# A change to a kernel

A Trainium2 kernel in Tile for eight cores. Each change is traced through the code before it is run; then its result is given, and at the end why.

## The inputs

From the reference program:

~~~python
D_MODEL = 2048
BATCH = 1
SEQ = 256
DEPTH = 1
HEAD_DIM = 128
N_HEADS = D_MODEL // HEAD_DIM
N_HEADS_SB = N_HEADS // 2
N_HEADS_DIL = N_HEADS - N_HEADS_SB
D_SB = N_HEADS_SB * HEAD_DIM
D_DIL = N_HEADS_DIL * HEAD_DIM
QKV_WIDTH = 3 * (D_SB + D_DIL)
DILATED_BRANCHES = ((128, 1), (512, 4), (2048, 16))
QUERY_BLOCK = 128
D_FF = 5504
CONV_WIDTH = 3
ROPE_THETA = 10000.0
RMS_EPS = 1e-6
kernel_name = 'hybrid_stickbreaking_dilated_convffn_layer'
_drawn_inputs = setup_float32
def setup_float32(seed: int = 0) -> dict:
    key = jax.random.key(0)
    ks = jax.random.split(key, 16)
    f32 = jnp.float32
    def gain(k, n):
        return 1.0 + 0.05 * jax.random.normal(k, (DEPTH, n), f32)
    return {
        'x': jax.random.normal(ks[0], (BATCH, SEQ, D_MODEL), f32),
        'pre_mix_gain': gain(ks[1], D_MODEL),
        'post_mix_gain': gain(ks[2], D_MODEL),
        'pre_ffn_gain': gain(ks[3], D_MODEL),
        'post_ffn_gain': gain(ks[4], D_MODEL),
        'w_in': jax.random.normal(ks[5], (DEPTH, D_MODEL, QKV_WIDTH), f32) * D_MODEL ** -0.5,
        'sb_out_gain': gain(ks[6], D_SB),
        'dil_out_gain': gain(ks[7], D_DIL),
        'w_out': jax.random.normal(ks[8], (DEPTH, D_SB + D_DIL, D_MODEL), f32) * (D_SB + D_DIL) ** -0.5,
        'w_up': jax.random.normal(ks[9], (DEPTH, D_MODEL, 2 * D_FF), f32) * D_MODEL ** -0.5,
        'conv_w': jax.random.normal(ks[10], (DEPTH, CONV_WIDTH, 2 * D_FF), f32) * CONV_WIDTH ** -0.5,
        'conv_b': 0.02 * jax.random.normal(ks[11], (DEPTH, 2 * D_FF), f32),
        'w_down': jax.random.normal(ks[12], (DEPTH, D_FF, D_MODEL), f32) * D_FF ** -0.5,
    }
def setup_float32(seed=0):
    import zlib
    import numpy as np
    out = dict(_drawn_inputs(seed))
    spreads = {}
    factors = {'conv_b': 3.435}
    for name, (base, spread) in spreads.items():
        noise = np.random.default_rng([zlib.crc32(name.encode()), seed]).standard_normal(out[name].shape)
        drawn = base * np.exp(spread * noise) if base else spread * noise
        out[name] = __import__('jax').numpy.asarray(drawn.astype(out[name].dtype))
    for name, factor in factors.items():
        out[name] = (out[name] * factor).astype(out[name].dtype)
    return out
def setup_inputs():
    return {k: jnp.asarray(v).astype(jnp.bfloat16) for k, v in setup_float32(0).items()}
~~~

## The kernel

This version passes the check below.

~~~python
import math
import numpy as np
import concourse.bass as bass
from concourse import mybir
BF = mybir.dt.bfloat16
F32 = mybir.dt.float32
I32 = mybir.dt.int32
ACT = mybir.ActivationFunctionType
ALU = mybir.AluOpType
AX = mybir.AxisListType
D = 2048
FF = 5504
FL = FF // 8
EPS = 1e-6
NEG = -1e30
CORES = ("core_a", "core_b", "hbm")
def input_shard_spec():
    return {
        "w_out": (None, None, CORES),
        "w_down": (None, None, CORES),
    }
def _bf16(a):
    import ml_dtypes
    return np.asarray(a, dtype=np.float32).astype(ml_dtypes.bfloat16)
def _constants():
    i = np.arange(128)
    kk, qq = i[:, None], i[None, :]
    def dil_count(d):
        ok = d >= 0
        return (ok & (d <= 128)).astype(int) + (ok & (d % 4 == 0)) + (ok & (d % 16 == 0))
    hi = np.zeros((2, 128, 2, 128), np.float32)
    lo = np.zeros((2, 128, 2, 128), np.float32)
    for b, d in enumerate([qq + 128 - kk, qq - kk]):
        hi[0, :, b] = np.where(d > 0, 0.0, NEG)
        c = dil_count(d)
        lg = np.where(c > 0, np.log(np.maximum(c, 1)), NEG).astype(np.float32)
        h = _bf16(lg).astype(np.float32)
        hi[1, :, b] = h
        lo[1, :, b] = np.where(c > 0, lg - h, 0.0)
    tri = np.where(kk >= qq, -1.0, 0.0)
    ones = np.ones((128, 1), np.float32)
    inv = 10000.0 ** (-np.arange(0, 128, 2, dtype=np.float32) / np.float32(128))
    ang = np.arange(256, dtype=np.float32)[None, :] * inv.astype(np.float32)[:, None]
    cos = np.concatenate([np.cos(ang), np.cos(ang)], 0)
    sin = np.concatenate([np.sin(ang), np.sin(ang)], 0)
    rot = np.zeros((128, 128), np.float32)
    for d in range(64):
        rot[d + 64, d] = -1.0
        rot[d, d + 64] = 1.0
    s = 128.0 ** -0.25
    per = []
    for t in range(2):
        sb, dl = float(t == 0), float(t == 1)
        per.append(np.concatenate([
            (cos if t else np.ones_like(cos)) * s, (sin if t else np.zeros_like(sin)) * s, rot, ones * sb, ones * dl, ones, ones,
            hi[t].reshape(128, 256), lo[t].reshape(128, 256), tri * sb,
        ], 1))
    per = np.stack([per[r // 4] for r in range(8)])
    for r in range(8):
        per[r, :, 642] = r % 2 == 0
        per[r, :, 643] = r % 2
    return _bf16(per), _bf16(np.eye(128))
def kernel(tc, ins, outs):
    nc = tc.nc
    out = outs[0]
    per_np, eye_np = _constants()
    per_d = nc.inline_tensor(per_np, name="per_core_tables")
    eye_d = nc.inline_tensor(eye_np, name="eye_table")
    WP = per_np.shape[2]
    sp, dve, act, pe, pool = nc.sync, nc.vector, nc.scalar, nc.tensor, nc.gpsimd
    from contextlib import ExitStack
    with ExitStack() as st:
        sb = st.enter_context(tc.sbuf_pool(name="sb", bufs=1))
        ps = st.enter_context(tc.psum_pool(name="ps", bufs=1))
        def T(shape, dt, name, tag=None):
            return sb.tile(shape, dt, name=name, **({"tag": tag} if tag else {}))
        def PS(shape, dt, name, bank):
            return ps.tile(shape, dt, name=name, tag=f"bank{bank}")
        HV = range(2)
        og = [T([128, 2, 8, 128], BF, f"og{h}") for h in HV]
        mg = [[T([128, 8, 128], BF, f"mg{h}{c}") for c in HV] for h in HV]
        sg1 = [T([8, 128], F32, f"sga{h}") for h in HV]
        sg2 = [T([8, 128], F32, f"sgb{h}") for h in HV]
        yg = [[T([128, 8, 256], BF, f"yg{h}{p}") for p in range(3)] for h in HV]
        fg = [T([128, 8, 256], BF, f"fg{h}") for h in HV]
        tg = [T([128, 8, 2], F32, f"tg{h}") for h in HV]
        xg = [b[:].rearrange("p i r t -> p (i r t)").rearrange("p (r c) -> p r c", r=8) for b in og]
        shared_bufs = og + mg[0] + mg[1] + sg1 + sg2 + yg[0] + yg[1] + fg + tg
        cc = st.enter_context(tc.collective(
            replica_groups=[list(range(8))], shared_outs=[b[:] for b in shared_bufs], sems=len(shared_bufs) + 6))
        sems = iter(cc.sems)
        def gather(dst, mine, rows=False):
            dst = dst[:]
            s = next(sems)
            inc = cc.remote_dma_broadcast_einops(dst, mine, remote_sem=s,
                                                 repeat="R p f -> S (R p) f" if rows else "R p f -> S p R f")
            trigger = cc.last_trigger
            cc.wait_inc(s, inc, acquire=[dst])
            return trigger
        eye = T([128, 128], BF, "eye")
        rowsA = T([40, 128], BF, "rowsA")
        act.dma_start(out=eye[:], in_=eye_d[:, :])
        act.dma_start(out=rowsA[0:16, :], in_=ins["pre_mix_gain"].rearrange("o (k p) -> (o k) p", p=128))
        act.dma_start(out=rowsA[16:32, :], in_=ins["pre_ffn_gain"].rearrange("o (k p) -> (o k) p", p=128))
        act.preload_act_table_set("natural_log_exp_and_others")
        x = ins["x"][0]
        xs = T([128, 2, 2048], BF, "xs", tag="xs")
        for c in range(4):
            sp.dma_start(out=xs[:, :, c * 512:(c + 1) * 512], in_=x.rearrange("(h p) c -> p h c", p=128)[:, :, c * 512:(c + 1) * 512])
        pid = sp.partition_id()
        c256 = pid * 256
        w_in = ins["w_in"][0].rearrange("(k p) c -> p k c", p=128)
        woff = (pid % 4) * 256 + (pid // 4) * 3072
        hoff = (pid % 4) * 256
        win = [T([128, 4, 3, 256], BF, f"win{k}", tag=f"w{k}") for k in range(4)]
        def load_win(kc, g):
            return sp.dma_start(out=win[kc][:, :, g, :], in_=w_in[:, kc * 4:kc * 4 + 4, bass.ds(woff + g * 1024, 256)])
        tab = T([128, WP], BF, "tab")
        per_r = per_d[bass.ds(pid, 1), :, :].rearrange("o p w -> (o p) w")
        for kc in range(4):
            for g in range(2):
                load_win(kc, g)
        sp.dma_start(out=tab[:, 0:644], in_=per_r[:, 0:644])
        load_win(0, 2)
        sp.dma_start(out=tab[:, 644:], in_=per_r[:, 644:])
        bulk = [load_win(kc, 2) for kc in range(1, 4)]
        for row, name, off in ((32, "post_mix_gain", c256), (34, "pre_ffn_gain", c256), (36, "sb_out_gain", hoff), (38, "dil_out_gain", hoff)):
            sp.dma_start(out=rowsA[row:row + 2, :], in_=ins[name][:, bass.ds(off, 256)].rearrange("o (k p) -> (o k) p", p=128))
        xo = T([128, 2, 256], BF, "xo")
        bulk.append(sp.dma_start(out=xo[:], in_=x.rearrange("(h p) c -> p h c", p=128)[:, :, bass.ds(c256, 256)]))
        def sync_after(i, j, why):
            tc.add_manual_dep(i.ins, j.ins.name, mybir.DependencyInfo(mybir.DependencyClass.Sync, mybir.DependencyReason.DATA), reason=why)
        def paced(depth=5, **kw):
            i = sp.dma_start(**kw)
            if len(bulk) >= depth:
                sync_after(i, bulk[-depth], "pace bulk loads")
            bulk.append(i)
            return i
        wo = T([128, 16, 256], BF, "wo", tag="xs")
        w_o = ins["w_out"][0].rearrange("(k p) c -> p k c", p=128)
        for i in range(4):
            paced(out=wo[:, i * 4:i * 4 + 4], in_=w_o[:, i * 4:i * 4 + 4])
        g3b = T([128, 256], BF, "g3b")
        sp.dma_start(out=g3b[:], in_=ins["post_ffn_gain"][:, bass.ds(c256, 256)].to_broadcast([128, 256]))
        rowsB = T([8, FL], BF, "rowsB")
        cw, cb = ins["conv_w"][0], ins["conv_b"]
        fo = pid * FL
        for g in range(2):
            o = fo + g * FF
            sp.dma_start(out=rowsB[g * 4:g * 4 + 3, :], in_=cw[:, bass.ds(o, FL)])
            sp.dma_start(out=rowsB[g * 4 + 3:g * 4 + 4, :], in_=cb[:, bass.ds(o, FL)])
        w_up = ins["w_up"][0].rearrange("(k p) c -> p k c", p=128)
        wuA = [T([128, 8, 752], BF, f"wuA{i}") for i in range(2)]
        wuB = [T([128, 8, 624], BF, f"wuB{i}") for i in range(2)]
        w_up_loads = []
        for grp in (((wuA, 0, 0, 0, 320), (wuB, 0, 1, 0, 256)), ((wuB, 256, 0, 320, 688),), ((wuA, 320, 1, 256, 688),)):
            for i in range(2):
                for dst, o, g, a, b in grp:
                    for k0 in range(0, 8, 2):
                        w_up_loads.append(paced(out=dst[i][:, k0:k0 + 2, o:o + b - a], in_=w_up[:, i * 8 + k0:i * 8 + k0 + 2, bass.ds(fo + g * FF + a, b - a)]))
        wdt = [T([128, 12, 256], BF, f"wd{i}", tag=f"w{i}") for i in range(4)]
        w_dn = ins["w_down"][0].rearrange("(r f) c -> f r c", r=8)
        tiles = [(0, 128), (128, 256), (320, 448), (448, 576), (576, 688), (256, 320)]
        for j in range(6):
            a, b = tiles[j]
            if j == 5:
                for r in range(2):
                    paced(depth=2, out=wdt[3][r * 64:r * 64 + 64, 4:8, :], in_=w_dn[a:b, r:8:2])
                break
            for r in range(0, 8, 4):
                i, e = divmod(j * 8 + r, 12)
                paced(depth=2, out=wdt[i][0:b - a, e:e + 4, :], in_=w_dn[a:b, r:r + 4])
        def wup(k, g, j):
            a, b = tiles[j]
            if j == 5:
                return wuA[k // 8][:, k % 8, 256:384]
            if g == 0:
                return wuA[k // 8][:, k % 8, a:b] if b <= 320 else wuB[k // 8][:, k % 8, a - 64:b - 64]
            return wuB[k // 8][:, k % 8, a:b] if b <= 256 else wuA[k // 8][:, k % 8, a + 64:b + 64]
        cosT, sinT, rotm, flags = tab[:, 0:256], tab[:, 256:512], tab[:, 512:640], tab[:, 640:644]
        m_hi, m_lo, tri = tab[:, 644:900], tab[:, 900:1156], tab[:, 1156:1284]
        E = mybir.EngineType
        st.enter_context(tc.manual_schedule(engines={E.PE, E.DVE, E.Activation, E.Pool}))
        warm = T([128, 512], BF, "warm")
        dve.memset(warm[:], 0.0)
        eyef = T([128, 128], F32, "eyef")
        ones256 = T([128, 256], BF, "ones256")
        pool.memset(ones256[:], 1.0)
        epsc = T([128, 1], F32, "epsc")
        pool.memset(epsc[:], EPS)
        onesm = T([128, 128], BF, "onesm")
        pool.memset(onesm[:], 1.0 / 128.0)
        ones8 = T([8, 128], F32, "ones8")
        pool.memset(ones8[:], 1.0 / D)
        usA = [T([128, 2, 130], F32, f"usA{j}") for j in range(6)]
        for j in range(6):
            pool.memset(usA[j][:, :, 0:2], 0.0)
        ys = [[T([128, 2, 128], BF, f"ys{h}{p}") for p in range(3)] for h in HV]
        for h in HV:
            pool.memset(ys[h][2][:], 0.0)
        pool.tensor_copy(eyef[:], eye[:])
        def keep_warm(n, bank):
            w = PS([128, 512], F32, "wps", bank)
            for _ in range(n):
                pe.matmul(w[:], lhsT=warm[:, 0:128], rhs=warm[:], start=True, stop=True)
        keep_warm(7, 3)
        gA = T([128, 40], F32, "gA")
        hT = T([128, 16, 256], BF, "hT", tag="hT")
        x2T = T([128, 16, 256], BF, "x2T", tag="x2T")
        sxp = T([128, 2, 4], F32, "sxp")
        junk = T([128, 512], BF, "junk")
        qk = [PS([128, 4, 128], F32, f"qk{h}", h) for h in HV]
        ptx = []
        def x2_chunk(q, kks=range(4)):
            for kk in kks:
                k = q * 4 + kk
                if q in (0, 3):
                    act.activation(x2T[:, k, :], ptx[q][:, kk, :], ACT.Copy, scale=gA[:, 16 + k:17 + k])
                else:
                    dve.tensor_scalar(out=x2T[:, k, :], in0=ptx[q][:, kk, :], scalar1=gA[:, 16 + k:17 + k], scalar2=None, op0=ALU.mult)
        for q in range(4):
            ptx.append(PS([128, 4, 256], BF, f"ptx{q}", 4 + q))
            for h in HV:
                for kk in range(4):
                    k = q * 4 + kk
                    pe.transpose(ptx[q][:, kk, h * 128:(h + 1) * 128], xs[:, h, k * 128:(k + 1) * 128], eye[:])
            if q == 0:
                pt = PS([128, 32], BF, "ptA", 2)
                pe.transpose(pt[:], rowsA[0:32, :], eye[0:32, 0:32])
                dve.tensor_copy(gA[:, 0:32], pt[:])
            for h in HV:
                act.activation(junk[:], xs[:, h, q * 512:(q + 1) * 512], ACT.Square, accum_out=sxp[:, h, q:q + 1])
            for kk in range(4):
                k = q * 4 + kk
                dve.tensor_scalar(out=hT[:, k, :], in0=ptx[q][:, kk, :], scalar1=gA[:, k:k + 1], scalar2=None, op0=ALU.mult)
        x2_chunk(0)
        def qk_mm(h, ks, gs=(0, 1)):
            for k in ks:
                for n in range(4):
                    i, g = divmod(n, 2)
                    if g not in gs:
                        continue
                    pe.matmul(qk[h][:, n, :], lhsT=win[k // 4][:, k % 4, g, i * 128:(i + 1) * 128], rhs=hT[:, k, h * 128:(h + 1) * 128],
                              start=(k == 0 and n == 0), stop=(k == 15 and n == 3))
        def v_mm(h, ks):
            for k in ks:
                pe.matmul(vp[h][:], lhsT=hT[:, k, h * 128:(h + 1) * 128], rhs=win[k // 4][:, k % 4, 2, :],
                          start=(k == 0), stop=(k == 15))
        sx = T([128, 2], F32, "sx")
        dve.reduce_sum(out=sx[:], in_=sxp[:], axis=AX.X)
        def rsqrt_mean(dst, src, tmp):
            act.activation(tmp, src, ACT.Ln, scale=1.0 / D, bias=epsc[:])
            return act.activation(dst, tmp, ACT.Exp, scale=-0.5)
        sxb = T([128, 256], F32, "sxb")
        r0b = T([128, 256], BF, "r0b")
        cosr = T([128, 256], BF, "cosr")
        sinr = T([128, 256], BF, "sinr")
        f32t = T([128, 256], F32, "f32t")
        keep_warm(3, 3)
        qk_mm(0, range(0, 4))
        qk_mm(1, range(0, 2))
        qk_mm(0, range(4, 8))
        spx = PS([128, 256], F32, "spx", 3)
        for h in HV:
            pe.matmul(spx[:, h * 128:(h + 1) * 128], lhsT=sx[:, h:h + 1].to_broadcast([128, 128]), rhs=eyef[:], start=True, stop=True)
        rsqrt_mean(r0b[:], spx[:], f32t[:])
        r0 = T([128, 2], F32, "r0")
        r0t = T([128, 2], F32, "r0t")
        qk_mm(0, range(8, 12))
        x2_chunk(1)
        x2_chunk(2)
        for g in range(2):
            qk_mm(0, range(12, 16), (g,))
        def each(name, shape, dt, tag=None):
            return [T(shape, dt, f"{name}{h}", tag=tag and f"{tag}{h}") for h in HV]
        q0, t1, t2 = each("q0_", [128, 4, 128], BF, "gl"), each("t1_", [128, 4, 128], BF, "ta"), each("t2_", [128, 4, 128], BF, "tb")
        qr = [T([128, 4, 128], BF, f"qr{h}") for h in HV]
        za, spl, P = ([T([128, 2, 1 + h, 128], dt, f"{n}{h}", tag=f"{n}{h}") for h in HV] for n, dt in (("za", F32), ("spl", BF), ("P", BF)))
        mx, dg, sq = each("mx", [128, 2], F32), each("dgm", [128, 2, 128], BF), each("sq", [128, 2, 2, 128], BF, "sq")
        d2, oT, vs = each("d2_", [128, 2, 128], F32), each("oT", [128, 2, 128], BF), each("vs", [128, 256], BF)
        TS = [slice(h * 128, (h + 1) * 128) for h in HV]
        isf = T([128, 4], F32, "isf")
        nall, ndil, dones, sones = (T([128, 128], BF, n) for n in ("nall", "ndil", "dones", "sones"))
        def bc(ap, n, at=1):
            shape = list(ap.shape)
            shape.insert(at, n)
            return ap.unsqueeze(at).to_broadcast(shape)
        def rope_a(h):
            act.activation(q0[h][:], qk[h][:], ACT.Copy)
            dve.tensor_tensor(out=t1[h][:], in0=q0[h][:], in1=bc(cosr[:, TS[h]], 4), op=ALU.mult)
        def rope_b(h, bank):
            rp = PS([128, 4, 128], F32, f"rp{h}", bank)
            pe.matmul(rp[:], lhsT=rotm, rhs=q0[h][:], start=True, stop=True)
            dve.tensor_tensor(out=t2[h][:], in0=rp[:], in1=bc(sinr[:, TS[h]], 4), op=ALU.mult)
            dve.tensor_tensor(out=qr[h][:], in0=t1[h][:], in1=t2[h][:], op=ALU.add)
        def scores(name, h, masks, bank):
            t = PS([128, 2, 1 + h, 128], F32, f"{name}{h}", bank)
            a = 0 if h else 128
            for n, m in enumerate(masks):
                pe.matmul(t[:].rearrange("p i b q -> p i (b q)"), lhsT=eye[:], rhs=bc(m[:, a:256], 2), start=(n == 0), stop=False)
            for i in HV:
                for b in range(1 + h):
                    pe.matmul(t[:, i, b, :], lhsT=qr[b][:, 2 * i + 1, :], rhs=qr[h][:, 2 * i, :], start=False, stop=(len(masks) == 1 and i == 1 and b == h))
            return t
        def sp_a(h, z):
            act.activation(za[h][:], z[:], ACT.Abs)
            act.activation(za[h][:], za[h][:], ACT.Exp, scale=-1.0)
        def sp_ln(h):
            act.activation(za[h][:], za[h][:], ACT.Ln, bias=1.0)
        def sp_b(h, z):
            dve.scalar_tensor_tensor(out=spl[h][:], in0=z[:], scalar=0.0, in1=za[h][:], op0=ALU.max, op1=ALU.add)
        def row_max(h, bank):
            t = PS([128, 2, 128 * (1 + h)], F32, f"zq{h}", bank)
            for b in range(1 + h):
                m = m_hi[:, 0:128] if b < h else m_hi[:, 128:256]
                pe.matmul(t[:, :, b * 128:(b + 1) * 128], lhsT=m, rhs=bc(eye[:], 2), start=(b == 0), stop=False)
            for i in HV:
                for b in range(1 + h):
                    pe.matmul(t[:, i, b * 128:(b + 1) * 128], lhsT=qr[h][:, 2 * i, :], rhs=qr[b][:, 2 * i + 1, :], start=False, stop=(i == 1 and b == h))
            return t
        def max_dg(h, t):
            dve.reduce_max(out=mx[h][:], in_=t[:], axis=AX.X)
            for i in HV:
                dve.tensor_scalar(out=dg[h][:, i, :], in0=eye[:], scalar1=mx[h][:, i:i + 1], scalar2=None, op0=ALU.mult)
        def probs(h, z2):
            pe.matmul(z2[:], lhsT=ndil[:], rhs=bc(dg[h][:], 1 + h, 2), start=False, stop=False)
            if h:
                pe.matmul(z2[:, :, 0, :], lhsT=nall[:], rhs=spl[h][:, :, 1, :], start=False, stop=False)
            pe.matmul(z2[:], lhsT=tri, rhs=spl[h][:], start=False, stop=True)
            act.activation(P[h][:], z2[:], ACT.Exp)
        def heads_a(h, bank, bank2):
            den = PS([128, 2, 128], F32, f"den{h}", bank2)
            pe.matmul(den[:], lhsT=sones[:], rhs=ones256[:], start=True, stop=False)
            for b in range(1 + h):
                pe.matmul(den[:], lhsT=dones[:], rhs=P[h][:, :, b, :], start=False, stop=(b == h))
            act.activation(sq[h][:, 1], den[:], ACT.Square, scale=math.sqrt(EPS))
            n = PS([128, 2, 128], F32, f"nd{h}", bank)
            for i in HV:
                for b in range(1 + h):
                    pe.matmul(n[:, i, :], lhsT=vs[b][:, i * 128:(i + 1) * 128], rhs=P[h][:, i, b, :], start=(b == 0), stop=(b == h))
            act.activation(sq[h][:, 0], n[:], ACT.Square)
            return n
        def heads_b(h, n, bank):
            ss = PS([128, 2, 128], F32, f"ss{h}", bank)
            for a in (1, 0):
                pe.matmul(ss[:], lhsT=onesm[:], rhs=sq[h][:, a], start=(a == 1), stop=(a == 0))
            act.activation(d2[h][:], ss[:], ACT.Ln)
            return act.activation(d2[h][:], d2[h][:], ACT.Exp, scale=-0.5)
        def heads_c(h, n):
            for i in HV:
                last = dve.scalar_tensor_tensor(out=oT[h][:, i, :], in0=n[:, i, :], scalar=hg[:, i:i + 1], in1=d2[h][:, i, :], op0=ALU.mult, op1=ALU.mult)
                gather(og[h][:, i], oT[h][:, i])
            if h:
                sync_after(w_up_loads[26], last, "keep the queue short for the head exchange")
        dve.tensor_tensor(out=cosr[:], in0=r0b[:], in1=cosT, op=ALU.mult)
        dve.tensor_tensor(out=sinr[:], in0=r0b[:], in1=sinT, op=ALU.mult)
        pool.tensor_copy(isf[:], flags)
        for t, src, col, m in ((nall, ones256, 0, -1.0), (ndil, ones256, 1, -1.0), (dones, ones256, 1, 1.0), (sones, onesm, 0, 1.0)):
            pool.tensor_scalar(out=t[:], in0=src[:, 0:128], scalar1=isf[:, col:col + 1], scalar2=m, op0=ALU.mult, op1=ALU.mult)
        rope_a(0)
        act.activation(sxb[:], spx[:], ACT.Copy)
        rsqrt_mean(r0[:], sx[:], r0t[:])
        x2_chunk(3, range(2))
        qk_mm(1, range(2, 4))
        rope_b(0, 4)
        vp = [PS([128, 256], F32, "vp0", 2)]
        v_mm(0, range(0, 8))
        zA = scores("z", 0, (m_hi,), 5)
        sp_a(0, zA)
        sp_ln(0)
        zqA = row_max(0, 6)
        max_dg(0, zqA)
        sp_b(0, zA)
        yA = scores("y", 0, (m_hi, m_lo), 3)
        v_mm(0, range(8, 16))
        act.activation(vs[0][:], vp[0][:], ACT.Copy, scale=r0[:, 0:1])
        probs(0, yA)
        hg = T([128, 2], F32, "hg")
        gg = T([128, 2], F32, "gg")
        ptb = PS([128, 8], BF, "ptb", 5)
        pe.transpose(ptb[:], rowsA[32:40, :], eye[32:40, 32:40])
        dve.tensor_copy(gA[:, 32:40], ptb[:])
        dve.tensor_scalar(out=hg[:], in0=gA[:, 36:38], scalar1=isf[:, 0:1], scalar2=None, op0=ALU.mult)
        dve.scalar_tensor_tensor(out=hg[:], in0=gA[:, 38:40], scalar=isf[:, 1:2], in1=hg[:], op0=ALU.mult, op1=ALU.add)
        dve.tensor_tensor(out=gg[:], in0=gA[:, 32:34], in1=gA[:, 34:36], op=ALU.mult)
        qk_mm(1, range(4, 5))
        nA = heads_a(0, 0, 6)
        qk_mm(1, range(5, 7))
        heads_b(0, nA, 4)
        heads_c(0, nA)
        x2_chunk(3, range(2, 4))
        qk_mm(1, range(7, 16))
        rope_a(1)
        vp.append(PS([128, 256], F32, "vp1", 3))
        v_mm(1, range(0, 8))
        rope_b(1, 5)
        xoT = T([128, 2, 256], BF, "xoT")
        def own_x(bank):
            pxo = PS([128, 2, 256], BF, "pxo", bank)
            for c in range(2):
                for h in HV:
                    pe.transpose(pxo[:, c, TS[h]], xo[:, h, c * 128:(c + 1) * 128], eye[:])
            act.activation(xoT[:], pxo[:], ACT.Copy)
        ms, sqm, m1, x1w, sqx = (each(n, [128, 2, 128], BF) for n in ("ms", "sqm", "m1", "x1w", "sqx"))
        st1, st2r = each("st1", [1, 128], F32), each("st2r", [1, 128], F32)
        def out_proj(h, banks):
            mp = [PS([128, 128], F32, f"mp{h}{c}", banks[c]) for c in range(2)]
            for i in range(2):
                for c in range(2):
                    for r in range(8):
                        pe.matmul(mp[c][:], lhsT=wo[:, 2 * r + i, c * 128:(c + 1) * 128], rhs=og[h][:, i, r, :],
                                  start=(i == 0 and r == 0), stop=(i == 1 and r == 7))
            scale = [lambda c=c: dve.tensor_scalar(out=ms[h][:, c], in0=mp[c][:], scalar1=gg[:, c:c + 1], scalar2=None, op0=ALU.mult) for c in range(2)]
            scale[0]()
            act.activation(sqm[h][:, 0], mp[0][:], ACT.Square)
            last = act.activation(sqm[h][:, 1], mp[1][:], ACT.Square)
            if h == 0:
                sync_after(w_up_loads[11], last, "keep the queue short for the mix exchange")
            scale[1]()
            return mp
        def mix_send(h, mp, bank):
            s1 = PS([1, 128], F32, f"s1_{h}", bank)
            for c in range(2):
                pe.matmul(s1[:], lhsT=ones256[:, 0:1], rhs=sqm[h][:, c], start=(c == 0), stop=(c == 1))
            act.activation(st1[h][:], s1[:], ACT.Copy)
            gather(mg[h][0], ms[h][:, 0])
            gather(sg1[h], st1[h][:], rows=True)
            for c in range(2):
                act.activation(m1[h][:, c], mp[c][:], ACT.Copy, scale=gA[:, 32 + c:33 + c])
            gather(mg[h][1], ms[h][:, 1])
        def cross_a(h):
            dve.tensor_tensor(out=m1[h][:], in0=m1[h][:], in1=bc(r1w[h][:], 2), op=ALU.mult)
            dve.tensor_tensor(out=x1w[h][:], in0=m1[h][:], in1=xoT[:, :, TS[h]], op=ALU.add)
            act.activation(sqx[h][:], x1w[h][:], ACT.Square)
        def cross_b(h, bank):
            s2 = PS([1, 128], F32, f"s2_{h}", bank)
            for c in range(2):
                pe.matmul(s2[:], lhsT=ones256[:, 0:1], rhs=sqx[h][:, c], start=(c == 0), stop=(c == 1))
            act.activation(st2r[h][:], s2[:], ACT.Copy)
            gather(sg2[h], st2r[h][:], rows=True)
        r1w = each("r1w", [128, 128], BF)
        r2s = each("r2s", [128, 128], F32)
        r1t, r2t = (each(n, [128, 128], F32, "rt") for n in ("r1t", "r2t"))
        def rsqrt(dst, mean, tmp):
            act.activation(tmp, mean, ACT.Ln, bias=epsc[:])
            return act.activation(dst, tmp, ACT.Exp, scale=-0.5)
        x1T = T([128, 2, 2, 8, 128], BF, "x1T", tag="hT")
        KORD = [*range(0, 16, 2), *range(1, 16, 2)]
        def mix_norm(h, bank):
            p = PS([128, 128], F32, f"sm{h}", bank)
            pe.matmul(p[:], lhsT=ones8[:], rhs=sg1[h][:], start=True, stop=True)
            rsqrt(r1w[h][:], p[:], r1t[h][:])
        def x1_chunk(h, q):
            a, b = ((0, 2), (2, 5), (5, 8), (8, 12), (12, 16))[q]
            c, a, b = a // 8, a % 8, (b - 1) % 8 + 1
            dst = x1T[:, h, c, a:b, :]
            dve.tensor_tensor(out=dst, in0=mg[h][c][:, a:b, :], in1=bc(r1w[h][:], b - a), op=ALU.mult)
            dve.tensor_tensor(out=dst, in0=dst, in1=x2T[:, 2 * a + c:2 * b + c - 1:2, TS[h]], op=ALU.add)
        def x1_norm(h, bank):
            p = PS([128, 128], F32, f"sn{h}", bank)
            pe.matmul(p[:], lhsT=ones8[:], rhs=sg2[h][:], start=True, stop=True)
            return rsqrt(r2s[h][:], p[:], r2t[h][:])
        x1o = T([128, 2, 256], BF, "x1o")
        def residual(bank):
            mn = PS([128, 2, 256], BF, "mn", bank)
            for h in HV:
                for c in range(2):
                    pe.transpose(mn[:, h, TS[c]], x1w[h][:, c], eye[:])
            act.activation(x1o[:], mn[:], ACT.Copy)
            for h in HV:
                gather(xg[h], x1o[:, h])
        gB = T([128, 48], F32, "gB")
        def conv_params(bank):
            ptc = PS([128, 7, 8], BF, "ptc", bank)
            for j, (a, b) in enumerate(tiles[:5] + [(256, 384), (192, 320)]):
                pe.transpose(ptc[0:b - a, j, :], rowsB[:, a:b], eye[0:8, 0:8])
            return ptc
        def conv_params_copy(ptc):
            dve.tensor_copy(gB[:, 0:32], ptc[:, 0:4, :].rearrange("p j s -> p (j s)"))
            dve.tensor_copy(gB[0:112, 32:40], ptc[0:112, 4, :])
            dve.tensor_copy(gB[0:64, 40:44], ptc[0:64, 5, 0:4])
            dve.tensor_copy(gB[64:128, 40:44], ptc[64:128, 6, 4:8])
        class Tile:
            def __init__(self, j, h, bank, acc):
                self.j, self.h, self.bank, self.tag = j, h, bank, acc
                self.n = tiles[j][1] - tiles[j][0] if j < 5 else 128
                self.G = 1 if j == 5 else 2
                self.u = None
            def mm(self, ks=range(16), gs=(0, 1)):
                if self.u is None:
                    self.u = PS([128, 2, 128], F32, f"u{self.j}{self.h}", self.bank)
                    self.first = True
                for k in (KORD[i] for i in ks):
                    for g in gs[:self.G]:
                        pe.matmul(self.u[0:self.n, g, :], lhsT=wup(k, g, self.j), rhs=x1T[:, self.h, k % 2, k // 2, :],
                                  start=self.first, stop=(k == 15 and g == self.G - 1))
                        self.first = False
            def conv_a(self):
                self.conv_us()
                self.conv_ids()
            def conv_us(self):
                n, G, j, h = self.n, self.G, self.j, self.h
                self.us = us = usA[j] if h == 0 else T([128, 2, 130], F32, f"usB{j}", tag=("za1", "spl1", "sq1")[j % 3])
                if h:
                    pool.tensor_copy(us[0:n, 0:G, 0:2], usA[j][0:n, 0:G, 128:130])
                dve.tensor_tensor(out=us[0:n, 0:G, 2:130], in0=self.u[0:n, 0:G, :], in1=bc(r2s[h][0:n, :], G), op=ALU.mult)
            def conv_ids(self):
                n, G, j, h, us = self.n, self.G, self.j, self.h, self.us
                self.acc = T([128, 2, 128], F32, f"acc{j}{h}", tag=self.tag)
                for g in range(G):
                    col = j * 8 + g * 4
                    act.activation(self.acc[0:n, g], us[0:n, g, 2:130], ACT.Identity, scale=gB[0:n, col + 2:col + 3], bias=gB[0:n, col + 3:col + 4])
            def tap(self, g, tap):
                n, col = self.n, self.j * 8 + g * 4 + tap
                dve.scalar_tensor_tensor(out=self.acc[0:n, g], in0=self.us[0:n, g, tap:tap + 128], scalar=gB[0:n, col:col + 1], in1=self.acc[0:n, g], op0=ALU.mult, op1=ALU.add)
            def conv_m(self):
                n, col = self.n, self.j * 8 + 4
                if self.G == 2:
                    self.t = T([128, 128], F32, f"tap{self.j}{self.h}", tag=("za0", "P1")[self.j % 2])
                    act.activation(self.t[0:n], self.us[0:n, 1, 0:128], ACT.Copy, scale=gB[0:n, col:col + 1])
            def conv_t(self):
                n = self.n
                for g in range(self.G):
                    self.tap(g, 1)
                    if g == 0:
                        self.tap(g, 0)
                if self.G == 2:
                    pool.tensor_tensor(out=self.acc[0:n, 1], in0=self.acc[0:n, 1], in1=self.t[0:n], op=ALU.add)
            def gelu(self):
                self.gl = T([128, 128], F32, f"gel{self.j}{self.h}", tag=f"gl{self.j % 2}")
                if self.j < 5:
                    return act.activation(self.gl[0:self.n], self.acc[0:self.n, 0], ACT.Gelu_apprx_tanh)
                return act.activation(self.gl[64:128], self.acc[0:64, 0], ACT.Gelu_apprx_tanh)
            def send(self):
                j, n, y = self.j, self.n, ys[self.h][self.j // 2]
                if j < 5:
                    pool.tensor_tensor(out=y[0:n, j % 2], in0=self.gl[0:n], in1=self.acc[0:n, 1], op=ALU.mult)
                else:
                    for p in range(2):
                        dve.scalar_tensor_tensor(out=y[p * 64:p * 64 + 64, 1], in0=self.gl[64:128], scalar=isf[64:128, 2 + p:3 + p], in1=self.acc[64:128, 0], op0=ALU.mult, op1=ALU.mult)
                if j % 2:
                    gather(yg[self.h][j // 2], y[:].rearrange("p a t -> p (a t)"))
        def down(h, f, cols, j):
            if j == 5:
                for m in range(4):
                    pe.matmul(f, lhsT=yc[h][:, m, :], rhs=wdt[3][:, 4 + m, cols], start=False, stop=(m == 3))
                return
            n = tiles[j][1] - tiles[j][0]
            for r in range(8):
                pe.matmul(f, lhsT=yg[h][j // 2][0:n, r, TS[j % 2]], rhs=wdt[(j * 8 + r) // 12][0:n, (j * 8 + r) % 12, cols],
                          start=(j == 0 and r == 0), stop=False)
        yc = [T([128, 4, 128], BF, f"yc{h}", ("gl0", "gl1")[h]) for h in HV]
        def join(h):
            dve.tensor_tensor(out=yc[h][:], in0=yg[h][2][:, 0:8:2, TS[1]], in1=yg[h][2][:, 1:8:2, TS[1]], op=ALU.add)
        mp = out_proj(0, (0, 2))
        mix_send(0, mp, 6)
        zB = scores("z", 1, (m_hi,), 7)
        sp_a(1, zB)
        zqB = row_max(1, 4)
        max_dg(1, zqB)
        v_mm(1, range(8, 12))
        mix_norm(0, 1)
        sp_ln(1)
        ptc = conv_params(5)
        v_mm(1, range(12, 16))
        act.activation(vs[1][:], vp[1][:], ACT.Copy, scale=r0[:, 1:2])
        yB = scores("y", 1, (m_hi, m_lo), 6)
        own_x(4)
        x1_chunk(0, 0)
        x1_chunk(0, 1)
        sp_b(1, zB)
        x1_chunk(0, 2)
        TAGS = ("ta0", "tb0", "ta1", "tb1")
        A = [Tile(j, 0, (0, 2, 4, 5, 6, 0)[j], TAGS[(0, 1, 2, 3, 0, 1)[j]]) for j in range(6)]
        B = [Tile(j, 1, (1, 3, 2, 4, 5, 6)[j], TAGS[(2, 3, 0, 1, 2, 3)[j]]) for j in range(6)]
        def mm01(*ks):
            for t in A[0:2]:
                t.mm(range(*ks))
        mm01(0, 5)
        probs(1, yB)
        x1_chunk(0, 3)
        x1_chunk(0, 4)
        mm01(5, 8)
        nB = heads_a(1, 1, 6)
        cross_a(0)
        conv_params_copy(ptc)
        mm01(8, 10)
        heads_b(1, nB, 3)
        mm01(10, 12)
        cross_b(0, 7)
        heads_c(1, nB)
        mm01(12, 16)
        A[2].mm(gs=(0,))
        A[3].mm(range(8), gs=(0,))
        x1_norm(0, 7)
        A[3].mm(range(8, 16), gs=(0,))
        A[0].conv_a()
        A[0].conv_m()
        A[1].conv_us()
        mp = out_proj(1, (1, 3))
        A[4].mm(range(5), gs=(0,))
        mix_send(1, mp, 7)
        A[0].conv_t()
        A[4].mm(range(5, 16), gs=(0,))
        A[1].conv_ids()
        A[1].conv_m()
        A[1].conv_t()
        A[2].mm(gs=(1,))
        A[2].conv_us()
        mix_norm(1, 1)
        cross_a(1)
        for q in range(5):
            x1_chunk(1, q)
        A[3].mm(gs=(1,))
        A[4].mm(gs=(1,))
        cross_b(1, 7)
        A[2].conv_ids()
        A[2].conv_m()
        A[5].mm()
        A[3].conv_us()
        A[2].conv_t()
        B[0].mm(range(8))
        last = x1_norm(1, 7)
        with tc.issue_after(last.ins):
            act.preload_act_table_set("gelu_apprx_tanh_and_others")
        B[0].mm(range(8, 16))
        for t in A[0:2]:
            t.gelu()
            t.send()
        A[3].conv_ids()
        A[2].gelu()
        seq = A[2:] + B
        for n, t in enumerate(seq):
            nx = seq[n + 1] if n + 1 < len(seq) else None
            if nx in B[1:]:
                nx.mm()
            early = n < 7
            if n:
                if early:
                    nx.conv_us()
                t.conv_m()
                t.conv_t()
                if early:
                    nx.conv_ids()
                last = t.gelu()
                seq[n - 1].send()
            if n == 2:
                residual(7)
            if nx and not early:
                nx.conv_a()
        with tc.issue_after(last.ins):
            act.preload_act_table_set("natural_log_exp_and_others")
        seq[-1].send()
        st2 = [T([128, 2], F32, f"st2{h}") for h in HV]
        for h in HV:
            dve.memset(st2[h][:], 0.0)
        fs = [T([128, 256], BF, f"fs{h}") for h in HV]
        s2 = T([128, 2], F32, "s2")
        r3 = T([128, 2], F32, "r3")
        r3t = T([128, 2], F32, "r3t")
        fin = T([128, 2, 2048], BF, "fin", tag="hT")
        dg3 = T([128, 128], BF, "dg3")
        for h in HV:
            join(h)
        pieces = [[slice(0, 256)], TS]
        for h in HV:
            for a, cols in enumerate(pieces[h]):
                w = cols.stop - cols.start
                f = PS([128, w], F32, f"fp{h}{a}", 1 + h + a)
                for j in range(6):
                    down(h, f[:], cols, j)
                act.activation(junk[:, 0:w], f[:], ACT.Square, scale=D ** -0.5, accum_out=st2[h][:, a:a + 1])
                if a == len(pieces[h]) - 1:
                    gather(tg[h], st2[h][:])
                dve.tensor_tensor(out=fs[h][:, cols], in0=f[:], in1=g3b[:, cols], op=ALU.mult)
                gather(fg[h][:, :, cols], fs[h][:, cols])
            dve.reduce_sum(out=s2[:, h:h + 1], in_=tg[h][:].rearrange("p r s -> p (r s)"), axis=AX.X)
            rsqrt(r3[:, h:h + 1], s2[:, h:h + 1], r3t[:, h:h + 1])
            def piece(a, b):
                return [t.rearrange("p r c -> p (r c)")[:, a:b] for t in (
                    fin[:, h].rearrange("p (r c) -> p r c", c=256), xg[h], fg[h][:])]
            def store(a, b):
                sp.dma_start(out=out[0, h * 128:(h + 1) * 128, a:b], in_=fin[:, h, a:b])
            def scaled(eng, a, b):
                o, x1, f = piece(a, b)
                if eng is act:
                    act.activation(o, f, ACT.Copy, scale=r3[:, h:h + 1])
                else:
                    eng.tensor_scalar(out=o, in0=f, scalar1=r3[:, h:h + 1], scalar2=None, op0=ALU.mult)
            def plus_x1(eng, a, b):
                o, x1, f = piece(a, b)
                eng.tensor_tensor(out=o, in0=o, in1=x1, op=ALU.add)
            if h == 0:
                scaled(act, 1280, 1536)
                scaled(act, 1536, 2048)
                scaled(act, 1024, 1280)
                scaled(dve, 0, 512)
                plus_x1(dve, 0, 512)
                plus_x1(pool, 1280, 1536)
                scaled(dve, 512, 1024)
                plus_x1(dve, 512, 1024)
                plus_x1(dve, 1536, 2048)
                plus_x1(dve, 1024, 1280)
                store(0, 1024)
                store(1024, 2048)
                continue
            dve.tensor_scalar(out=dg3[:], in0=eye[:], scalar1=r3[:, h:h + 1], scalar2=None, op0=ALU.mult)
            acc = [PS([128, 512], F32, f"acc_out{n}", 4 + n) for n in range(2)]
            for n in range(2):
                pe.matmul(acc[n][:], lhsT=eye[:], rhs=piece(1024 + n * 512, 1536 + n * 512)[1], start=True, stop=False)
            for n in range(2):
                a, b = 1024 + n * 512, 1536 + n * 512
                pe.matmul(acc[n][:], lhsT=dg3[:], rhs=piece(a, b)[2], start=False, stop=True)
                act.activation(piece(a, b)[0], acc[n][:], ACT.Copy)
            scaled(dve, 0, 512)
            plus_x1(dve, 0, 512)
            store(0, 512)
            scaled(pool, 768, 1024)
            plus_x1(pool, 768, 1024)
            store(1024, 1536)
            scaled(dve, 512, 768)
            plus_x1(dve, 512, 768)
            store(512, 1024)
            act.dma_start(out=out[0, h * 128:(h + 1) * 128, 1536:2048], in_=fin[:, h, 1536:2048])
~~~

## The check

Each version is built for the chip and then run in the instruction-level simulator with its race detector on. The run must end, and the outputs must be finite and agree with the reference within bounds. A version can fail by a data race, a semaphore race, a deadlock, NaN or inf, wrong values, a read of memory that it has not written, or a refusal by the build. The simulator fills memory that was never written with NaN and refuses most reads of bytes that still belong to an earlier tile. Tile gives a tile its slot at its first write; tiles of one tag take their slots in the order in which the code first writes them, while other ready work may be reordered; a deadlock over slots is found when the kernel is built. The race detector takes semaphore waits and drains, with what follows from them, as order. Queue order serves between TensorE's matmuls and transposes, except in the row-tile case below; on another engine it does not order a compute instruction's write after an earlier compute instruction's read, whatever the distance. It also counts as data races, when nothing orders them, two engines on one PSUM bank and 32-partition quadrant, reads included; two matmuls from different row tiles of one tiling mode into one bank and quadrant; and two Pool instructions in which different Q7 cores both read or both write the same 16 partitions, the cores being counted from each operand's start partition. A wait on an engine's compute instruction covers its earlier compute instructions. Most reads of SBUF or PSUM bytes last written under another tensor's name are refused, padding included.

## Change 1, to the kernel above

~~~diff
--- before.py
+++ after.py
@@ -502,7 +502,7 @@
                 n, G, j, h = self.n, self.G, self.j, self.h
                 self.us = us = usA[j] if h == 0 else T([128, 2, 130], F32, f"usB{j}", tag=("za1", "spl1", "sq1")[j % 3])
                 if h:
-                    pool.tensor_copy(us[0:n, 0:G, 0:2], usA[j][0:n, 0:G, 128:130])
+                    dve.tensor_copy(us[0:n, 0:G, 0:2], usA[j][0:n, 0:G, 128:130])
                 dve.tensor_tensor(out=us[0:n, 0:G, 2:130], in0=self.u[0:n, 0:G, :], in1=bc(r2s[h][0:n, :], G), op=ALU.mult)
             def conv_ids(self):
                 n, G, j, h, us = self.n, self.G, self.j, self.h, self.us
@@ -565,7 +565,6 @@
         v_mm(1, range(12, 16))
         act.activation(vs[1][:], vp[1][:], ACT.Copy, scale=r0[:, 1:2])
         yB = scores("y", 1, (m_hi, m_lo), 6)
-        own_x(4)
         x1_chunk(0, 0)
         x1_chunk(0, 1)
         sp_b(1, zB)
@@ -576,7 +575,9 @@
         def mm01(*ks):
             for t in A[0:2]:
                 t.mm(range(*ks))
-        mm01(0, 5)
+        mm01(0, 2)
+        own_x(4)
+        mm01(2, 5)
         probs(1, yB)
         x1_chunk(0, 3)
         x1_chunk(0, 4)
@@ -611,13 +612,15 @@
         cross_a(1)
         for q in range(5):
             x1_chunk(1, q)
+            if q == 3:
+                A[3].conv_us()
         A[3].mm(gs=(1,))
         A[4].mm(gs=(1,))
         cross_b(1, 7)
         A[2].conv_ids()
         A[2].conv_m()
         A[5].mm()
-        A[3].conv_us()
+        A[3].conv_ids()
         A[2].conv_t()
         B[0].mm(range(8))
         last = x1_norm(1, 7)
@@ -627,27 +630,25 @@
         for t in A[0:2]:
             t.gelu()
             t.send()
-        A[3].conv_ids()
         A[2].gelu()
         seq = A[2:] + B
         for n, t in enumerate(seq):
             nx = seq[n + 1] if n + 1 < len(seq) else None
             if nx in B[1:]:
                 nx.mm()
-            early = n < 7
             if n:
-                if early:
+                if nx:
                     nx.conv_us()
+                else:
+                    join(0)
                 t.conv_m()
                 t.conv_t()
-                if early:
+                if nx:
                     nx.conv_ids()
                 last = t.gelu()
                 seq[n - 1].send()
             if n == 2:
                 residual(7)
-            if nx and not early:
-                nx.conv_a()
         with tc.issue_after(last.ins):
             act.preload_act_table_set("natural_log_exp_and_others")
         seq[-1].send()
@@ -660,65 +661,66 @@
         r3t = T([128, 2], F32, "r3t")
         fin = T([128, 2, 2048], BF, "fin", tag="hT")
         dg3 = T([128, 128], BF, "dg3")
-        for h in HV:
-            join(h)
-        pieces = [[slice(0, 256)], TS]
-        for h in HV:
-            for a, cols in enumerate(pieces[h]):
-                w = cols.stop - cols.start
-                f = PS([128, w], F32, f"fp{h}{a}", 1 + h + a)
-                for j in range(6):
-                    down(h, f[:], cols, j)
-                act.activation(junk[:, 0:w], f[:], ACT.Square, scale=D ** -0.5, accum_out=st2[h][:, a:a + 1])
-                if a == len(pieces[h]) - 1:
-                    gather(tg[h], st2[h][:])
-                dve.tensor_tensor(out=fs[h][:, cols], in0=f[:], in1=g3b[:, cols], op=ALU.mult)
-                gather(fg[h][:, :, cols], fs[h][:, cols])
+        def down_piece(h, a, cols, bank):
+            w = cols.stop - cols.start
+            f = PS([128, w], F32, f"fp{h}{a}", bank)
+            for j in range(6):
+                down(h, f[:], cols, j)
+            act.activation(junk[:, 0:w], f[:], ACT.Square, scale=D ** -0.5, accum_out=st2[h][:, a:a + 1])
+            if cols.stop == 256:
+                gather(tg[h], st2[h][:])
+            dve.tensor_tensor(out=fs[h][:, cols], in0=f[:], in1=g3b[:, cols], op=ALU.mult)
+            gather(fg[h][:, :, cols], fs[h][:, cols])
+        def norm(h):
             dve.reduce_sum(out=s2[:, h:h + 1], in_=tg[h][:].rearrange("p r s -> p (r s)"), axis=AX.X)
             rsqrt(r3[:, h:h + 1], s2[:, h:h + 1], r3t[:, h:h + 1])
-            def piece(a, b):
-                return [t.rearrange("p r c -> p (r c)")[:, a:b] for t in (
-                    fin[:, h].rearrange("p (r c) -> p r c", c=256), xg[h], fg[h][:])]
-            def store(a, b):
-                sp.dma_start(out=out[0, h * 128:(h + 1) * 128, a:b], in_=fin[:, h, a:b])
-            def scaled(eng, a, b):
-                o, x1, f = piece(a, b)
-                if eng is act:
-                    act.activation(o, f, ACT.Copy, scale=r3[:, h:h + 1])
-                else:
-                    eng.tensor_scalar(out=o, in0=f, scalar1=r3[:, h:h + 1], scalar2=None, op0=ALU.mult)
-            def plus_x1(eng, a, b):
-                o, x1, f = piece(a, b)
-                eng.tensor_tensor(out=o, in0=o, in1=x1, op=ALU.add)
-            if h == 0:
-                scaled(act, 1280, 1536)
-                scaled(act, 1536, 2048)
-                scaled(act, 1024, 1280)
-                scaled(dve, 0, 512)
-                plus_x1(dve, 0, 512)
-                plus_x1(pool, 1280, 1536)
-                scaled(dve, 512, 1024)
-                plus_x1(dve, 512, 1024)
-                plus_x1(dve, 1536, 2048)
-                plus_x1(dve, 1024, 1280)
-                store(0, 1024)
-                store(1024, 2048)
-                continue
-            dve.tensor_scalar(out=dg3[:], in0=eye[:], scalar1=r3[:, h:h + 1], scalar2=None, op0=ALU.mult)
-            acc = [PS([128, 512], F32, f"acc_out{n}", 4 + n) for n in range(2)]
-            for n in range(2):
-                pe.matmul(acc[n][:], lhsT=eye[:], rhs=piece(1024 + n * 512, 1536 + n * 512)[1], start=True, stop=False)
-            for n in range(2):
-                a, b = 1024 + n * 512, 1536 + n * 512
-                pe.matmul(acc[n][:], lhsT=dg3[:], rhs=piece(a, b)[2], start=False, stop=True)
-                act.activation(piece(a, b)[0], acc[n][:], ACT.Copy)
-            scaled(dve, 0, 512)
-            plus_x1(dve, 0, 512)
-            store(0, 512)
-            scaled(pool, 768, 1024)
-            plus_x1(pool, 768, 1024)
-            store(1024, 1536)
-            scaled(dve, 512, 768)
-            plus_x1(dve, 512, 768)
-            store(512, 1024)
-            act.dma_start(out=out[0, h * 128:(h + 1) * 128, 1536:2048], in_=fin[:, h, 1536:2048])
+        def piece(h, a, b):
+            return [t.rearrange("p r c -> p (r c)")[:, a:b] for t in (
+                fin[:, h].rearrange("p (r c) -> p r c", c=256), xg[h], fg[h][:])]
+        def store(eng, h, a, b):
+            eng.dma_start(out=out[0, h * 128:(h + 1) * 128, a:b], in_=fin[:, h, a:b])
+        def scaled(eng, h, a, b):
+            o, x1, f = piece(h, a, b)
+            if eng is act:
+                act.activation(o, f, ACT.Copy, scale=r3[:, h:h + 1])
+            else:
+                eng.tensor_scalar(out=o, in0=f, scalar1=r3[:, h:h + 1], scalar2=None, op0=ALU.mult)
+        def plus_x1(eng, h, a, b):
+            o, x1, f = piece(h, a, b)
+            eng.tensor_tensor(out=o, in0=o, in1=x1, op=ALU.add)
+        down_piece(0, 0, slice(0, 256), 1)
+        join(1)
+        down_piece(1, 0, TS[0], 2)
+        norm(0)
+        scaled(act, 0, 1280, 1536)
+        scaled(act, 0, 1536, 2048)
+        scaled(dve, 0, 0, 512)
+        plus_x1(dve, 0, 0, 512)
+        scaled(dve, 0, 512, 1024)
+        down_piece(1, 1, TS[1], 3)
+        plus_x1(pool, 0, 1280, 1536)
+        plus_x1(dve, 0, 512, 1024)
+        store(sp, 0, 0, 1024)
+        scaled(act, 0, 1024, 1280)
+        plus_x1(dve, 0, 1536, 2048)
+        plus_x1(dve, 0, 1024, 1280)
+        store(sp, 0, 1024, 2048)
+        acc = [PS([128, 512], F32, f"acc_out{n}", 4 + n) for n in range(2)]
+        for n in range(2):
+            pe.matmul(acc[n][:], lhsT=eye[:], rhs=piece(1, 1024 + n * 512, 1536 + n * 512)[1], start=True, stop=False)
+        norm(1)
+        dve.tensor_scalar(out=dg3[:], in0=eye[:], scalar1=r3[:, 1:2], scalar2=None, op0=ALU.mult)
+        for n in range(2):
+            o, x1, f = piece(1, 1024 + n * 512, 1536 + n * 512)
+            pe.matmul(acc[n][:], lhsT=dg3[:], rhs=f, start=False, stop=True)
+            act.activation(o, acc[n][:], ACT.Copy)
+        scaled(dve, 1, 0, 512)
+        plus_x1(dve, 1, 0, 512)
+        store(sp, 1, 0, 512)
+        scaled(pool, 1, 768, 1024)
+        plus_x1(pool, 1, 768, 1024)
+        store(sp, 1, 1024, 1536)
+        scaled(dve, 1, 512, 768)
+        plus_x1(dve, 1, 512, 768)
+        store(sp, 1, 512, 1024)
+        store(act, 1, 1536, 2048)
~~~

### Trace

1. Hunks in order.
 - `conv_us`: the halo copy moves from `pool` to `dve`, touching `us` and `usA[j]` columns 128:130.
 - `own_x(4)` moves behind `mm01(0, 2)`. It uses bank 4, `xo`, `xoT`.
 - `A[3].conv_us()` moves into the `x1_chunk(1, q)` loop at q == 3. It reads `A[3].u` in bank 5 and `r2s[0]`, and writes `usA[3]`. `A[3].conv_ids()` takes its former place and leaves the spot after the sends.
 - Pipeline loop: `conv_us` and `conv_ids` for every `nx` from n = 1 on; `join(0)` moves into the last trip (tag `gl0`).
 - Tail: `down_piece`, `norm`, `piece`, `store`, `scaled`, `plus_x1` take `h`. The half-0 output work is interleaved with half 1. Banks 1, 2, 3, 4, 5.

2. Halo copy. For B tiles `us` is a fresh tile with tags `za1`, `spl1`, `sq1`. `dve.tensor_copy(us[0:n, 0:G, 0:2], usA[j][0:n, 0:G, 128:130])` has one SBUF input and one SBUF output, both F32 starting at partition 0, which is legal for VectorE. Columns 128:130 of `usA[j]` were written by the A tile's `conv_us`, under that name. The next DVE instruction writes columns 2:130, which are disjoint. Nothing fails here.

3. `own_x(4)`. Bank 4 is held by `zqB` (from `row_max(1, 4)`), then `pxo`, then `A[2].u`. Is the order of first writes kept? `max_dg(1, zqB)` precedes, and `A[2].mm(gs=(0,))` comes after `mm01(12, 16)`, so it is kept. The groups left open by `mm01(0, 2)` lie in banks 0 and 2. The transposes clear bits only in bank 4: the Trainium skill's PSUM page limits the clear to the bank and quadrants written. `xoT` is first read in `cross_a(0)`, after `mm01(5, 8)`, so it is written in time.

4. `A[3].conv_us()` at q == 3. The instruction is `dve.tensor_tensor(out=us[0:n, 0:G, 2:130], in0=self.u[0:n, 0:G, :], ...)`. For j = 3, `tiles[3]` is (448, 576), so n = 128, and G = 2 because j is not 5. The read covers `u[0:128, 0:2, :]`, which is 256 F32 columns, bytes 0 to 1023 of bank 5. Are both halves written by then?

5. Writers of `A[3].u` in the code's order: `A[3].mm(range(8), gs=(0,))` and `A[3].mm(range(8, 16), gs=(0,))`, both before `out_proj(1, ...)`. In `mm`, `for g in gs[:self.G]` with `gs=(0,)` gives g = 0 only, so `self.u[0:n, 0, :]` is written: bytes 0 to 511.
 The g = 1 writer is `A[3].mm(gs=(1,))`. In the hunk that line is unchanged context and stands after the `for q in range(5)` loop. The trips are: q = 0, 1, 2 run only `x1_chunk`; q = 3 runs `x1_chunk` and then `A[3].conv_us()`; q = 4 runs `x1_chunk`; then comes `A[3].mm(gs=(1,))`. No other call writes g = 1 of this tile, since `A[2].mm(gs=(1,))` is tile 2 in bank 4.

6. Could Tile put the matmuls first? Dependences follow the traced order. The DVE read is traced before the matmul write, so the pair becomes a write after a read: the g = 1 matmuls must wait for the DVE read. PE and DVE are also in `manual_schedule`. So the read comes first on every schedule.

7. What lies in bytes 512 to 1023 of bank 5? The earlier tenants are `ptx[1]`, `zA`, `ptb`, `rp1` and `ptc`. `rp1` is [128, 4, 128] F32 and wrote all 2048 bytes through `rope_b(1, 5)`. `ptc` is [128, 7, 8] BF, 112 bytes, and does not reach byte 512. So the upper half was last written under `rp1`, while the read goes by the name of `u30`. The `start=True` of the first g = 0 matmul clears bits, not data, and writes no g = 1 column. The check refuses such a read; no schedule gives these bytes a write under `u30` first.

8. In the passing code `A[3].conv_us()` stood after `A[5].mm()`, behind `A[3].mm(gs=(1,))`, so both halves were then complete. The `A[2].conv_us()` a few lines above is sound, because `A[2].mm(gs=(1,))` stands directly before it. The contrast confines the fault to tile 3.

9. Pipeline loop. `seq` has 10 tiles. At n = 1, t = A[3] and nx = A[4]: `A[4].conv_us()` runs after both halves of A[4]. At n = 4 to 8, `nx.mm()` precedes `nx.conv_us()`. At n = 9, `join(0)` first writes `yc0` in `gl0`, while `seq[8].send()` (B[4], `gel41`, tag `gl0`) is traced later in that trip. Can that block for ever? The pending reader is a Pool product of `gl` and `acc`, and both come from trip n = 8. Between it and its inputs there is no DVE instruction after `join(0)`, because B[5] has G = 1 and issues no Pool work in `conv_t`. The wait runs one way, so no cycle shows in the instructions. How the builder treats a slot whose reader is traced later is not printed.

10. Tail. `join(1)` uses `gl1`, after `seq[-1].send()`, the last reader of B[5]'s `gl`. `down_piece` takes banks 1, 2, 3. `cols.stop == 256` sends `tg[0]` once and `tg[1]` only on the second piece, after both `st2[1]` columns are written. Each half still has the same gathers. The half-0 stores follow the last writes of columns 0:1024 and 1024:2048 (1280:1536 by Pool, the others by DVE). For half 1, 1024:2048 comes from `acc`, and 0:512, 512:768 and 768:1024 are each scaled and summed before their store. `r3[:, 1:2]` is written by `norm(1)` before `dg3`. All ranges are covered.

11. Weighing. The tile 3 read of an unwritten PSUM half is met on every schedule, ahead of the reordered pipeline and tail. The slot question of step 9 is only a possibility at build. The forecast is that the run stops at the DVE multiply of `A[3].conv_us()`, reading bytes of bank 5 that still belong to an earlier tile.

Verdict before the run: it reads memory that it has not written, or goes out of bounds (chance of passing: 3 in 100).

### Result

The version read memory that it had not written, or went out of bounds.

~~~text
concourse.bass_interp.WorkerFailure: Worker process crashed during simulation: 1 (exit code 1), 2 (exit code 1), 4 (exit code 1), 5 (exit code 1), 6 (exit code 1), 8 (exit code 1)
Worker 1 raised RuntimeError: Attempt to read data for psum tensor u30_893 (id: 38) accessed memory that's potentially conflicting with
- rp1_625 (line 78, id: 21)
(The other workers' errors are in this exception's `raised`, and on stderr.)
~~~

## Trying a fix

Steps 5 and 7 found it: `u30` is `A[3].u` in bank 5, and `rp1` is the earlier tenant there. The g = 1 matmuls must precede the read. Since `x1_chunk` issues no TensorE work, lifting them above the loop keeps both the early `A[3].conv_us()` and the matmul order.

~~~diff
--- before.py
+++ after.py
@@ -611,9 +611,9 @@
         mix_norm(1, 1)
         cross_a(1)
+        A[3].mm(gs=(1,))
         for q in range(5):
             x1_chunk(1, q)
             if q == 3:
                 A[3].conv_us()
-        A[3].mm(gs=(1,))
         A[4].mm(gs=(1,))
         cross_b(1, 7)
~~~

Both 128-column halves of `u30` are then written before the multiply reads them. The matmuls read only half 0 of `x1T`, already complete, and the TensorE queue is unchanged, so no new wait cycle or bank tenant appears. What remains is what the first fault hid: `join(0)` claims `gl0` before `seq[8].send()` is traced. That send waits on nothing behind the join, so the slot should come free, but the builder's handling is the main doubt. Chance of passing: 82 in 100.

The patched version passed the check.

The run confirms that `A[3].mm(gs=(1,))` above the loop closes the refusal and that the early `A[3].conv_us()` can stay; the patched version was not run on a chip. It cures the fault, since the data read is now the product. The multiply must wait for the g = 1 matmuls, as it needs to. Moving `A[3].conv_us()` behind them also mends it, but loses its place among the chunks.

## Why change 1 failed

The deciding rule comes from the stated check: most reads of SBUF or PSUM bytes last written under another tensor's name are refused, this DVE read among them. The passing kernel was protected by `A[3].conv_us()` standing after `A[3].mm(gs=(1,))`.

A chip would be harmed too (not run): `first_mm` clears bits and not data, so the read returns stale rotary values, which would enter the g = 1 half of `usA[3]` and the convolution.

The trace in hindsight. The forecast was right. Steps 4 to 7 decided it.

Step 9's "there is no DVE instruction after `join(0)`" holds for what `seq[8].send()` waits on, but is false if read as the order of the code. At n = 9 `t.conv_t()` issues two DVE taps for g = 0 after `join(0)`; the g = 1 tap and the Pool add are skipped. The send does not wait for those taps: its inputs come from trip n = 8, and no Pool instruction of B[5] stands before it in that trip.

The doubt there about the `gl0` slot is settled for the checker: the patched version keeps `join(0)` in that place and passed. The halo copy, the moved `own_x(4)` and the interleaved tail passed with it, though no run tested any of them alone.

To carry over. When a read of a tile is moved earlier, check that every byte it spans is written under that tile's name by an instruction issued before the new place. Where separate calls write the column groups of a PSUM tile, check each group that the read spans.
